# A change to a kernel

A Trainium2 kernel in raw Bass. Each change is traced through the code before it is run; then its result is given, and at the end why.

## The inputs

From the reference program:

~~~python
D_MODEL = 1024
BATCH = 1
SEQ = 1024
DEPTH = 1
N_MLA_HEADS = 4
MLA_NOPE_DIM = 64
MLA_ROPE_DIM = 32
MLA_QK_DIM = MLA_NOPE_DIM + MLA_ROPE_DIM
MLA_V_DIM = 64
MLA_Q_RANK = 384
MLA_KV_RANK = 256
MLA_WIDTH = N_MLA_HEADS * MLA_V_DIM
N_FOX_HEADS = 4
FOX_HEAD_DIM = 64
FOX_WIDTH = N_FOX_HEADS * FOX_HEAD_DIM
FOX_FORGET_BIAS_INIT = 3.0
S5_GROUPS = 16
S5_GROUP_CH = 16
S5_STATE = 64
S5_WIDTH = S5_GROUPS * S5_GROUP_CH
N_BRANCHES = 3
BRANCH_WIDTH = 256
D_FF = 2816
CONV_WIDTH = 3
Q_BLOCK = 128
ROPE_THETA = 10000.0
NORM_EPS = 1e-6
NEG_INF = -1e30
IN_WIDTHS = (MLA_Q_RANK, MLA_KV_RANK, MLA_ROPE_DIM,
             FOX_WIDTH, FOX_WIDTH, FOX_WIDTH, N_FOX_HEADS,
             S5_WIDTH, N_BRANCHES * D_MODEL)
D_IN = sum(IN_WIDTHS)
kernel_name = "hybrid_mla_fox_s5_gated_trunk"
~~~

The reference program's inputs, by name, type and shape:

~~~text
x: float32 [1, 1024, 1024]
positions: int32 [1, 1024]
attn_norm_g: float32 [1, 1024]
w_in: float32 [1, 1024, 4772]
q_lat_norm_g: float32 [1, 384]
w_uq: float32 [1, 384, 4, 96]
kv_lat_norm_g: float32 [1, 256]
w_ukv: float32 [1, 256, 4, 128]
mla_q_norm_g: float32 [1, 96]
mla_k_norm_g: float32 [1, 96]
fox_q_norm_g: float32 [1, 64]
fox_k_norm_g: float32 [1, 64]
fox_f_bias: float32 [1, 4]
s5_lambda_re: float32 [1, 16, 64]
s5_lambda_im: float32 [1, 16, 64]
s5_b_re: float32 [1, 16, 64, 16]
s5_b_im: float32 [1, 16, 64, 16]
s5_c_re: float32 [1, 16, 16, 64]
s5_c_im: float32 [1, 16, 16, 64]
s5_d: float32 [1, 16, 16]
s5_log_step: float32 [1, 16]
s5_w_glu: float32 [1, 256, 256]
s5_b_glu: float32 [1, 256]
w_branch: float32 [1, 3, 256, 1024]
w_out: float32 [1, 1024, 1024]
ffn_norm_g: float32 [1, 1024]
w_up: float32 [1, 1024, 5632]
ffn_conv_w: float32 [1, 3, 5632]
w_down: float32 [1, 2816, 1024]
~~~

## The kernel

This version passes the check below. Parts that the changes do not touch are left out, as marked.

~~~python
from contextlib import ExitStack
import math
import numpy as np
import concourse.bass as bass
from concourse import mybir
F32 = mybir.dt.float32
F32R = mybir.dt.float32r
BF16 = mybir.dt.bfloat16
I32 = mybir.dt.int32
ALU = mybir.AluOpType
ACT = mybir.ActivationFunctionType
AX = mybir.AxisListType
P = 128
T, D, KD = 1024, 1024, 8
TT = T // P
BANK = 512
Q_RANK, KV_RANK = 384, 256
H, NOPE, ROPE = 4, 64, 32
QK = NOPE + ROPE
VD = 64
FH, FD = 4, 64
GR, GC, ST = 16, 16, 64
# ... lines 23 to 25 left out
EPS = 1e-6
# ... lines 27 to 31 left out
C_F = C_FQ + 768
C_U = C_F + FH
# ... lines 34 to 53 left out
def cols(tensor, off, *dims):
    n = math.prod(dims)
    ap = tensor[:, off:off + n]
    if len(dims) == 1:
        return ap
    names = "abcd"[:len(dims)]
    return ap.rearrange(f"p ({' '.join(names)}) -> p {' '.join(names)}",
                        **{k: v for k, v in zip(names[1:], dims[1:])})
def setup(nc, ctx, ins):
# ... lines 63 to 76 left out
    m.R = m.sb("split_arena", [P, RW], F32R)
    r_at = nc.sbuf_base - 4 * RW
    m.F = m.sb("plain_arena", [P, FW], F32)
    f_at = nc.sbuf_base - 4 * FW
    def plain_in_r(name, off, n):
        return nc.alloc_sbuf_tensor_at(name, [P, n], F32, offset=r_at + 4 * off)[:]
    def split_in_f(name, off, n):
        return nc.alloc_sbuf_tensor_at(name, [P, n], F32R, offset=f_at + 4 * off)[:]
    m.plain_in_r, m.split_in_f = plain_in_r, split_in_f
# ... lines 86 to 89 left out
    m.vecs = m.sb("vecs", [P, 3 * P])
# ... lines 91 to 101 left out
    m.dve_step, m.pool_step = (Chain(ctx.enter_context(nc.semaphore(n))) for n in ("dve_step", "pool_step"))
# ... lines 103 to 105 left out
    m.scr_act = nc.dram_tensor("scr_act", (FF // P, P, T), F32, kind="Internal").ap()
    m.scr_lat = nc.dram_tensor("scr_lat", (P, TT * 672), F32, kind="Internal").ap()
# ... lines 108 to 110 left out
class NormAndTurn:
# ... lines 112 to 114 left out
        self.sq_done, self.ms_done, self.rstd_done, self.scaled, self.turned, self.hi_done, self.done = (
            m.sem(f"{tag}_{n}") for n in ("sq", "ms", "rstd", "scaled", "turned", "hi", "lo"))
        self.ssq, self.rstd, self.expo = m.stat[:, 0:TT], m.stat[:, 8:8 + TT], m.stat[:, 16:16 + TT]
# ... lines 118 to 146 left out
    def turn(self, pe, fills):
        for n in fills:
            half, k = divmod(n, KD)
            if k == 0:
                pe.wait_ge(self.scaled, 4 * half + 4)
# ... lines 152 to 163 left out
    def lo(self, dve, fills):
        for n in fills:
            half, k = divmod(n, KD)
            cut = slice(half * BANK, (half + 1) * BANK)
# ... lines 168 to 170 left out
def stage_load_norm_project(m):
    nc = m.nc
# ... lines 173 to 199 stand in the diff
    w_hi_done, w_lo_done, prod, out_act, out_dve = (m.sem(n) for n in ("pw_hi", "pw_lo", "p_prod", "p_act", "p_dve"))
    m.lat_out, m.u_out = m.sem("lat_out"), m.sem("u_out")
    lat_ssq, lat_expo, lat_rstd = m.stat[:, 24:40], m.stat[:, 40:56], m.statb[:, 0:2 * TT]
    lat_parts = ((0, Q_RANK), (Q_RANK, Q_RANK + KV_RANK))
    lat_sq, lat_ms, lat_rstd_done, lat_normed = (m.sem(f"p_lat_{n}") for n in ("sq", "ms", "rstd", "normed"))
# ... lines 205 to 209 left out
    pair_mm, pair_copied, pair_added, b_sums, sums_made, sum_hi, sum_lo = (
        m.sem(f"pair_{n}") for n in ("mm", "copied", "added", "b_sums", "sums_made", "sum_hi", "sum_lo"))
    def part(a, tokens, inner):
# ... lines 213 to 224 left out
        return 8 * (1, 7, 6, 5).index(j) + 2 * t + 2
    def adds(block, t=3):
# ... lines 227 to 238 stand in the diff
        return sum(len(pieces(i // TT, i % TT)) for i in range(n % 2, n + 1, 2))
    LAST = (nch - 1) * TT
# ... lines 241 to 248 stand in the diff
    fb, flat = m.rowg[:, 320:324], lambda a: a.rearrange("p t h -> p (t h)")
    sq_done, ms_done, rstd_done, fox_const, z_done, e_done, log_done, sum_done = (
        m.sem(f"fox_{n}") for n in ("sq", "ms", "rstd", "const", "z", "e", "log", "sum"))
    scaled = m.fox_scaled = m.sem("fox_scaled")
    m.fox_bias = m.sem("fox_bias")
    m.fox_gain = [m.colv[:, 155 + i:156 + i] for i in range(2)]
    m.prod_all = lambda eng: eng.wait_ge(prod, tiles)
    m.gate_fill = GateFill(m, GATE_PLAN)
# ... lines 257 to 264 stand in the diff
        for i in range(4):
            sp.dma_start(nrm.rows[:, i, :], m.ins["x"][0, i * P:(i + 1) * P, :]).then_inc(x_in[i], 16)
        n = chunks[0][1]
        for (a, b), done in zip(FIRST, first_in):
            sp.dma_start(raw[0][:, a:b, 0:n], w_src[:, a:b, 0:n]).then_inc(done, 16)
# ... lines 270 to 272 left out
        at = 0
# ... lines 274 to 277 left out
        for i, v in enumerate((m.ins["fox_q_norm_g"], m.ins["fox_k_norm_g"])):
            sp.dma_start(m.colv[0:FD, 155 + i:156 + i], v[0].rearrange("(d o) -> d o", o=1)).then_inc(row_in, 16)
# ... lines 280 to 288 left out
        sp.wait_ge(w_lo_done, b_split(2))
# ... lines 290 to 307 stand in the diff
        m.pool_step(nc.gpsimd.memset(m.ident[:], 0.0))
        m.pool_step(nc.gpsimd.affine_select(out=m.ident[:], in_=m.ident[:], compare_op=ALU.not_equal, fill=1.0,
                                            base=0, pattern=[[-1, P]], channel_multiplier=1))
        m.pool_step(nc.gpsimd.tensor_copy(m.identb[:], m.ident[:]))
        m.pool_step(nc.gpsimd.memset(m.maskb[:], 0.0))
        nc.gpsimd.affine_select(out=m.maskb[:], in_=m.maskb[:], compare_op=ALU.is_ge, fill=NEG,
                                base=0, pattern=[[-1, P]], channel_multiplier=1).then_inc(const, 1)
        pool.wait_ge(const, 1)
        nrm.powers(pool)
        m.pool_step(nc.gpsimd.memset(lat_expo, -0.5))
        pool.wait_ge(vec_turned, 1)
        for i in range(2):
            ssq_part, expo_part, rstd_part = (a.rearrange("p (n t) -> p n t", n=2)[:, :, 4 * i:4 * i + 4] for a in (lat_ssq, lat_expo, lat_rstd))
            pool.wait_ge(lat_ms, i + 1)
            nc.gpsimd.tensor_tensor(rstd_part, ssq_part, expo_part, ALU.pow).then_inc(lat_rstd_done, 1)
        pool.wait_ge(w_lo_done, b_split(6))
        m.pool_step(nc.gpsimd.memset(flat(half_power), -0.5))
# ... lines 325 to 340 stand in the diff
        pe.wait_ge(vec_in, 96)
        for j in range(CONV):
            nc.tensor.transpose(m.ps[:, 5, j * P:j * P + 44], m.vecs[0:44, j * P:(j + 1) * P], m.ident[0:44, 0:44])
        nc.tensor.transpose(m.ps[:, 5, 3 * P:3 * P + 67], m.vecs[0:67, 0:P], m.ident[0:67, 0:67]).then_inc(vec_turned, 1)
        def product(c, t, k, bank):
            width = chunks[c][1]
            hi, lo = (a[:, k, t * P:(t + 1) * P] for a in (m.h_hi, m.h_lo))
            wh, wl = w_hi[c % 2][:, k, 0:width], w_lo[c % 2][:, k, 0:width]
# ... lines 349 to 356 left out
        for half in range(2):
# ... lines 358 to 391 left out
        for t in range(TT):
# ... lines 393 to 397 left out
            for k in range(KD):
                if t == 0 and k % HALF == 0:
                    pe.wait_ge(w_lo_done, b_split(6) + 1 + k // HALF)
# ... lines 401 to 406 left out
        pe.wait_ge(out_act, copied(LAST + 4))
        pe.wait_ge(out_dve, copied(LAST + 5))
    def scalar(act):
# ... lines 410 to 412 left out
        at = 44
        for v in (m.ins["attn_norm_g"], m.ins["ffn_norm_g"], m.ins["q_lat_norm_g"], m.ins["kv_lat_norm_g"], m.ins["s5_b_glu"]):
            n = v.shape[1] // P
            act.dma_start(m.vecs[at:at + n, 0:P], v[0].rearrange("(r c) -> r c", c=P)).then_inc(vec_in, 16)
            at += n
        def split(c, half):
            if c == 0:
                act.wait_ge(raw_in[1], 16)
                src = raw[1]
# ... lines 422 to 428 stand in the diff
                act.wait_ge(raw_in[RAW_OF[n]], {0: 16, 1: 32, 6: 16}[n])
# ... lines 430 to 433 left out
            nc.scalar.activation(b_hi[1 - n % 2], quarter[RAW_OF[n]], ACT.Copy).then_inc(w_hi_done, 1)
        def sum_high(z, made, after, parts):
            act.wait_ge(sums_made, made)
            act.wait_ge(*after)
            for to, src in parts:
                nc.scalar.activation(to, src, ACT.Copy).then_inc(sum_hi, 1)
        def copy_block(j, tokens, half):
            for t in range(4):
                act.wait_ge(pair_mm, mm_of(j, t))
                for to, first, width in pair_pieces(half, 4 * tokens + t):
                    nc.scalar.activation(to, m.ps[:, PAIR_BANK[j] + t, first:first + width], ACT.Copy).then_inc(pair_copied, 1)
                yield
        def split_first(i):
            (a, b), n = FIRST[i], chunks[0][1]
            act.wait_ge(first_in[i], 16)
            nc.scalar.activation(w_hi[0][:, a:b, 0:n], raw[0][:, a:b, 0:n], ACT.Copy).then_inc(w_hi_done, 1)
        def lat_squares(t):
            act.wait_ge((out_act, out_dve)[t % 2], copied(t))
            act.wait_ge(pair_added, adds((t // 4, 0), t % 4))
            for i, (a, b) in enumerate(lat_parts):
# ... lines 454 to 466 stand in the diff
        split_first(0)
# ... lines 468 to 485 left out
        def pair():
# ... lines 487 to 508 left out
            for t in range(4):
                next(p5)
                if t < 3:
# ... lines 512 to 518 stand in the diff
            if n % 2 == 0:
# ... lines 520 to 544 stand in the diff
            step(V.tensor_tensor(s1, e, den, ALU.mult))
            step(V.tensor_tensor(s2, s1, s1, ALU.mult))
            step(V.tensor_scalar(acc, s2, 2.0 / 17, 2.0 / 15, ALU.mult, ALU.add))
            for k in (13, 11, 9, 7, 5, 3, 1):
                step(V.tensor_tensor(acc, acc, s2, ALU.mult))
                step(V.tensor_scalar(acc, acc, 2.0 / k, None, ALU.add))
            step(V.tensor_tensor(acc, acc, s1, ALU.mult))
            V.scalar_tensor_tensor(out=z, in0=z, scalar=0.0, in1=acc, op0=ALU.min, op1=ALU.subtract).then_inc(log_done, 1)
        def forget_sums():
# ... lines 554 to 559 left out
            q_hi, q_lo = (a[:, :, 0:FH, FD + 2 * FH + i] for i, a in ((0, aug_r), (1, m.aug)))
            k_hi, k_lo = (a[:, :, FH, FD + i:FD + 2 * FH:2] for i, a in ((0, aug_r), (1, m.aug)))
            step(V.tensor_copy(q_hi, cum))
# ... lines 563 to 582 stand in the diff
            dve.wait_ge(w_hi_done, b_split(n))
            V.tensor_tensor(b_lo[1 - n % 2], quarter[RAW_OF[n]], f32(b_hi[1 - n % 2]), ALU.subtract).then_inc(w_lo_done, 1)
        def b_sum(n, to, x, y, op):
            if n:
                dve.wait_ge(b_sums, n)
            V.tensor_tensor(quarter[to], quarter[x], quarter[y], op).then_inc(b_sums, 1)
        a11, a12, a21, a22 = ([f32(part(a, t, i)) for a in (m.h_hi, m.h_lo)] for t in range(2) for i in range(2))
        def first_sum():
            dve.wait_ge(nrm.done, 2 * KD)
            for cut, to in ((slice(0, 2), spare), (slice(2, 4), s_sum[1][:, 2:4])):
                step(V.tensor_tensor(to, a11[0][:, cut], a21[0][:, cut], ALU.subtract))
                step(V.tensor_tensor(to, to, a11[1][:, cut], ALU.add))
                ins = V.tensor_tensor(to, to, a21[1][:, cut], ALU.subtract)
# ... lines 596 to 636 left out
        def pair():
# ... lines 638 to 667 left out
            split(1, 0), split(1, 1)
            add_block(5, 1, 1, 3, 5)
# ... lines 670 to 677 stand in the diff
            nc.vector.tensor_tensor(w_lo[0][:, a:b, 0:n], raw[0][:, a:b, 0:n], f32(w_hi[0][:, a:b, 0:n]), ALU.subtract).then_inc(w_lo_done, 1)
        def norms(first, last):
            nrm.mean(dve, first)
            for i in range(first, last):
# ... lines 682 to 687 stand in the diff
        nc.vector.tensor_copy(m.colv[:, 132:155], m.ps[:, 5, 3 * P + 44:3 * P + 67]).then_inc(vec_done, 1)
# ... lines 689 to 711 left out
        for n in range(tiles):
            if n == 4:
                nrm.lo(dve, range(KD + 4, 2 * KD))
                first_sum()
                dve.wait_ge(raw_in[1], 48)
# ... lines 717 to 750 stand in the diff
class GateFill:
    PER_HALF = 3 * KD
    def __init__(self, m, plan):
# ... lines 754 to 756 left out
        at = 2 * KD * T
        self.raw, self.stage = cols(m.F, 17920, KD, P), cols(m.F, 17408, BANK)
        at += 12 * T
        self.w_hi = [cols(m.R, at + 2 * i * T, KD, P) for i in range(2)]
        self.w_lo = [cols(m.R, at + (2 * i + 1) * T, KD, P) for i in range(2)]
        self.w_in, self.hi, self.lo, self.half_mm, self.out, self.stored = (
            m.lasting_sem(f"gate_{n}") for n in ("w_in", "hi", "lo", "mm", "out", "stored"))
        self.at = {"pe": 0, "act": 0}
        self.copied = self.split = self.loaded = self.saved = 0
        self.w_src = m.ins["w_in"][0].rearrange("(k p) n -> p k n", p=P)
    def load(self, sp):
        u, self.loaded = self.loaded, self.loaded + 1
        if u < self.count:
            d, n = divmod(u, 3)
            if u:
                sp.wait_ge(self.lo, u)
            sp.dma_start(self.raw, self.w_src[:, :, C_G + n * D + d * P:C_G + n * D + (d + 1) * P]).then_inc(self.w_in, 16)
# ... lines 774 to 785 left out
    def tensor(self, pe, n):
        m, nc = self.m, self.m.nc
        for i in range(self.at["pe"], self.at["pe"] + n):
# ... lines 789 to 797 left out
            src = (m.h_hi, m.h_lo, m.h_hi)[which]
# ... lines 799 to 830 left out
    def gpsimd(self, pool, n):
        for u in range(self.split, min(self.split + n, self.count)):
            pool.wait_ge(self.hi, u + 1)
            self.m.nc.gpsimd.tensor_tensor(self.w_lo[u % 2], self.raw, f32(self.w_hi[u % 2]), ALU.subtract).then_inc(self.lo, 1)
        self.split += n
# ... lines 836 to 846 left out
FOX_FILL = [(14, 9), (4, 11), (2, 10), (0, 12), (0, 10), (0, 6), (8, 6), (8, 10)] + LATER_HEAD * (H - 2) + LAST_HEAD
# ... lines 848 to 855 left out
PAIRS = TT // 2
# ... lines 857 to 860 left out
class Attention:
# ... lines 862 to 873 left out
        self.S = [m.ps[:, 2 * i:2 * i + 2, :].rearrange("p b n -> p (b n)") for i in range(2)]
# ... lines 875 to 880 left out
        self.at = {f: n for n, f in enumerate(fills)}
# ... lines 882 to 885 left out
        which = {3: ("q", h + 1, 0), 5: ("q", h + 1, 1), 6: ("k", h + 1, 0), 7: ("k", h + 1, 1)}
# ... lines 887 to 904 left out
    def turn(self, pe, f):
# ... lines 906 to 913 left out
        else:
# ... lines 915 to 919 left out
            src = self.q_of if what == "q" else self.k_of
# ... lines 921 to 930 left out
        S = self.S[s % 2]
# ... lines 932 to 939 left out
    def values(self, pe, n):
# ... lines 941 to 950 left out
        last = 2 * p + 1
        for j in range(last + 1):
            tiles, to = (slice(first, second + 1, second - first), o) if j < last else (slice(second, second + 1), o[:, 1:2, :])
# ... lines 954 to 992 left out
    def place(self, f):
# ... lines 994 to 998 left out
        what, h, half = x
        to = self.q_t if what == "q" else self.k_t
# ... lines 1001 to 1011 left out
        (hi, _), src = self.place(f)
        gain = self.gain["qk".index(x[0])] if self.gain and x[0] in "qk" else 1.0
        self.m.nc.scalar.activation(hi, src, ACT.Copy, scale=gain).then_inc(self.hi, 1)
# ... lines 1015 to 1025 left out
        h, half = divmod(g, 2)
# ... lines 1027 to 1030 left out
        h, half, main, other = self.out_rows(g)
# ... lines 1032 to 1036 left out
        h, half, _, _ = self.out_rows(g)
# ... lines 1038 to 1079 left out
        S, least, mask = self.S[b][:, 0:keys], self.nmax[:, b:b + 1], self.mask_of(s)
# ... lines 1081 to 1087 left out
        V = self.m.nc.vector
# ... lines 1089 to 1093 left out
        (hi, lo), src = self.place(f)
        dve.wait_ge(self.hi, f + 1)
        what = self.fills[f][0]
        if self.gain and what in "qk":
# ... lines 1098 to 1102 left out
        h, half, main, _ = self.out_rows(g)
# ... lines 1104 to 1107 left out
        h, half, _, _ = self.out_rows(g)
# ... lines 1109 to 1112 left out
    def vector(self, dve, between=lambda dve: None, second=lambda what: None):
        for f in self.first_fills():
            self.split_lo(dve, f)
        between(dve)
        self.maximum(dve, 0)
        self.maximum(dve, 1)
        second("q")
        for s in range(ATT_STEPS + 1):
            h, i = divmod(s, TT)
            last = h + 1 >= H
            if s < ATT_STEPS:
                self.norm(dve, s)
            if i == 7 and not last:
                self.maximum(dve, s + 1)
            if s:
                for f in self.fills_of("p", s - 1):
                    self.split_lo(dve, f)
            if self.later:
                self.later(dve, s, True)
            if s + 2 < ATT_STEPS and i != 6:
                self.maximum(dve, s + 2)
            if s == 0:
                second("k")
            if s < ATT_STEPS:
                for f in self.qk_fills(s):
                    self.split_lo(dve, f)
            if s % 4 == 1 and s > 4:
                self.out_sum(dve, s // 4 - 1)
            if s % 4 == 2 and s > 4:
                self.out_lo(dve, s // 4 - 1)
            if self.later:
                self.later(dve, s, False)
        g = ATT_STEPS // 4 - 1
        self.out_sum(dve, g)
        self.out_lo(dve, g)
class PairedScores(Attention):
# ... lines 1149 to 1181 left out
        keys, at = (i + 1) * P, slice(i * P, (i + 1) * P)
        S = self.S[s % 2]
# ... lines 1184 to 1195 left out
        cut, bank = slice(x[2] * BANK, (x[2] + 1) * BANK), self.m.ps[:, 4 + f % 2, :]
# ... lines 1197 to 1209 left out
        (hi, _), src = self.place(f)
        gain = self.gain_of(f, KR if x[0] == "q" else FD)
        self.m.nc.scalar.activation(hi, src, ACT.Copy, scale=gain).then_inc(self.hi, 1)
# ... lines 1213 to 1222 left out
        (hi, lo), src = self.place(f)
# ... lines 1224 to 1226 left out
    def copy_q(self, pool, h, half):
        cut = slice(half * BANK, (half + 1) * BANK)
        pool.wait_ge(self.hi, self.at["q", h, half] + 1)
        self.m.nc.gpsimd.tensor_copy(self.q_both[0:FD, cut], f32(self.q_high[0:FD, cut])).then_inc(self.q_copied, 1)
def stage_fox(m):
    nc = m.nc
    aug = m.aug
    W0 = 2 * KD * T
    q_t = [cols(m.R, W0 + i * T, T) for i in range(2)]
    vv = [cols(m.R, W0 + 4 * T + h * T, TT, 2 * VD) for h in range(H)]
    k_t = [cols(m.R, W0 + 10 * T + i * T, T) for i in range(2)]
# ... lines 1238 to 1240 left out
    m.br_hi = cols(m.R, W0, 6, T)
    m.br_lo = cols(m.R, W0 + 6 * T, 6, T)
# ... lines 1243 to 1250 stand in the diff
        pe.wait_ge(v_lo, h + 1)
    fill = m.gate_fill
    bias_turned, bias_in_place = m.sem("fox_bias_turned"), m.sem("fox_bias_in_place")
    att = PairedScores(m, q_t, k_t, bias_in_place, vv, q_t, k_t, p_buf, pt, osum, 1, ready, fill, FOX_FILL, m.fox_gain, v_ready)
    att.mask_rows = ((2, m.bf16_in_r("fox_mask", W0 + 3 * T + BANK, T)),)
    bias_rows = m.ps[0:KR - FD, 1:3, :].rearrange("p b n -> p (b n)")
    att.first_bias = lambda act: bias_copy(act, 0)
    def sync(sp):
        fill.store(sp, 0)
        fill.load(sp)
        fill.store(sp, 1)
# ... lines 1262 to 1268 stand in the diff
            hi, lo = value_halves(vv, h)
            pool.wait_ge(v_hi, h + 1)
            nc.gpsimd.tensor_tensor(lo, fv[:, :, h, :], f32(hi), ALU.subtract).then_inc(v_lo, 1)
        made = OPENING[1]
        for s in range(ATT_STEPS):
            ahead, behind = FOX_FILL[s]
            made += ahead
            for f in att.qk_fills(s):
                what, h, half = att.fills[f]
                if what == "q":
                    fill.gpsimd(pool, min(FOX_UNITS + 1, fill.begun(made)) - fill.split)
                    att.copy_q(pool, h, half)
            made += behind
        fill.gpsimd(pool, FOX_UNITS + 1 - fill.split)
    def bias_copy(act, half):
        act.wait_ge(bias_turned, 1)
        cut = slice(half * BANK, (half + 1) * BANK)
        nc.scalar.activation(k_t[1][FD:KR, cut], bias_rows[:, cut], ACT.Copy).then_inc(bias_in_place, 1)
# ... lines 1287 to 1293 left out
    def scalar(act):
        att.scalar(act, second_bias, values)
        fill.copy_made(act)
    def tensor(pe):
        pe.wait_ge(m.fox_bias, 2)
        pe.wait_ge(m.fox_aug_ready, 1)
        for t in range(TT):
            tr = nc.tensor.transpose(m.ps[0:KR - FD, 1 + t // 4, t % 4 * P:(t % 4 + 1) * P], aug[:, t, FH, FD:KR], m.ident[:])
# ... lines 1302 to 1308 stand in the diff
PI_A = 6.28125
# ... lines 1310 to 1313 left out
def reduced(nc, step, ang, turns, absang):
    V = nc.vector
    step(V.tensor_scalar(turns, ang, 1.0 / TWO_PI, ROUND, ALU.mult, ALU.add))
    step(V.tensor_scalar(turns, turns, ROUND, None, ALU.subtract))
    for part in (PI_A, PI_B, PI_C):
        step(V.scalar_tensor_tensor(out=ang, in0=turns, scalar=-part, in1=ang, op0=ALU.mult, op1=ALU.add))
    step(V.tensor_scalar(ang, ang, PI32, -PI32, ALU.min, ALU.max))
    step(V.scalar_tensor_tensor(out=absang, in0=ang, scalar=-1.0, in1=ang, op0=ALU.mult, op1=ALU.min))
    return V.tensor_scalar(absang, absang, math.pi / 2, None, ALU.add)
def stage_mla(m, proj, fox, fox_att):
    nc = m.nc
    past_scope, past = m.held_by, m.scope()
    lat = cols(m.F, 0, TT, 672)
    W0 = 2 * KD * T
# ... lines 1328 to 1331 left out
    w_lo = [cols(m.split_in_f(f"mla_w_lo{i}", at, r * n), 0, r, n) for i, (at, r, n) in enumerate(((15360, 3, H * QK), (16512, 1, 512), (6608, 1, 512)))]
    w_hi = [cols(m.R, W0 + 10 * T, 3, H * QK)] + [cols(m.R, W0 + at, 1, H * 2 * NOPE) for at in (7 * T, 7 * T + 512)]
# ... lines 1334 to 1353 left out
    rstd = m.stat[:, 0:64].rearrange("p (f n t h) -> p f n t h", f=2, n=2, h=H)
    gq, gk = m.rowg[:, 0:QK], m.rowg[:, QK:2 * QK]
    lat_in, w_in, pos_in, const, pos_t, ms_done, rstd_done, ang_done, rope_done, w_hi_done, w_lo_done, filled, lat_hi_done, lat_lo_done, q_prod, kv_prod, q_out, kv_out, k_out, v_hi, prep = (
# ... lines 1357 to 1372 left out
    def scale(which, h, half, V=nc.vector, step=m.dve_step):
        a, g = ((k, gk), (q, gq))[which]
        if half is None:
            x, r = a[:, :, h, :].rearrange("p (f t) d -> p f t d", f=2), rstd[:, :, which, :, h].unsqueeze(3).to_broadcast([P, 2, PAIRS, QK])
            tiles = slice(0, TT)
        else:
            tiles = slice(PAIRS * half, PAIRS * (half + 1))
# ... lines 1380 to 1383 left out
    def rope(which, h, tiles, sn, cs, tmp, V=nc.vector, step=m.dve_step):
# ... lines 1385 to 1398 left out
        for which in (1, 0):
# ... lines 1400 to 1408 left out
        for h, which, turned in LATER[s]:
# ... lines 1410 to 1415 left out
    att = Attention(m, "mlaa", QK, lambda h, t: q[:, t, h, :], lambda h, t: k[:, t, h, :],
                    vv, q_t, k_t, p_buf, pt, osum, 0, ready, fill, MLA_FILL, gain, None, m.statb, rows_ready, later)
    att.mask_rows = ((2, m.bf16_in_r("mla_mask0", W0 + BANK, T)), (2 * TT, m.bf16_in_r("mla_mask1", W0 + T + BANK, T)))
# ... lines 1419 to 1427 left out
    def lat_cut(f):
        return slice(f % 2 * BANK, (f % 2 + 1) * BANK)
    flat_lat = lat.rearrange("p a b -> p (a b)")
    EARLY = 6 * 672
    def load_lat(sp, late):
        part = slice(EARLY, TT * 672) if late else slice(0, EARLY)
        sp.dma_start(flat_lat[:, part], m.scr_lat[:, part]).then_inc(lat_in, 16)
    def load_values_w(sp, r):
        sp.dma_start(w_raw[1 + r][:, 0, :], m.ins["w_ukv"][0, r * P:(r + 1) * P].rearrange("p h d -> p (h d)")).then_inc((w_in, last_w_in)[r], 16)
# ... lines 1437 to 1443 stand in the diff
        fill.sync(sp, 1)
# ... lines 1445 to 1467 left out
    def gpsimd(pool):
        proj.gpsimd(pool)
        fox.gpsimd(pool)
        fill.gpsimd(pool, 1)
        pool.wait_ge(fox_att.o_lo, FH)
        nc.gpsimd.memset(expo, -0.5).then_inc(const, 1)
        for j, f in enumerate(INV_FREQ):
            nc.gpsimd.memset(inv_freq[:, j:j + 1], f).then_inc(const, 1)
        pool.wait_ge(const, 1 + len(INV_FREQ))
        fill.gpsimd(pool, 1)
        pool.wait_ge(ms_done, 1)
        nc.gpsimd.tensor_tensor(m.stat[:, 0:32], m.stat[:, 0:32], expo, ALU.pow).then_inc(rstd_done, 1)
        pool.wait_ge(ms_done, 2)
        by_head, power = (a.rearrange("p (c h) -> p c h", h=H) for a in (m.stat[:, 32:64], expo))
        nc.gpsimd.tensor_tensor(by_head[:, :, 0:1], by_head[:, :, 0:1], power[:, :, 0:1], ALU.pow).then_inc(rstd_done, 1)
        m.pool_step.on(pool)
        pool.wait_ge(q_prod, TT)
        att.make_mask(pool, 0)
        pool.wait_ge(prep, 1)
        fill.gpsimd(pool, 1)
        nc.gpsimd.tensor_tensor(by_head[:, :, 1:H], by_head[:, :, 1:H], power[:, :, 1:H], ALU.pow).then_inc(rstd_done, 1)
        pool.wait_ge(att.normed, 2)
        fill.gpsimd(pool, 1)
        m.pool_step.on(pool)
        pool.wait_ge(rstd_done, 3)
        pool.wait_ge(k_out, 3)
        pool.wait_ge(q_out, TT)
        for h in range(2, H):
            later_head(pool, h)
            fill.gpsimd(pool, 1)
        pool.wait_ge(att.pv, PAIRS)
        att.make_mask(pool, 1)
        fill.gpsimd(pool, MLA_UNITS - 4 - (H - 2))
# ... lines 1501 to 1589 left out
    def vector(dve):
        proj.vector(dve)
        fox.vector(dve)
        step = m.dve_step.on(dve)
        V = nc.vector
# ... lines 1595 to 1623 left out
        def square_sums(t):
# ... lines 1625 to 1628 left out
            if at == PAIRS - 1:
                dve.wait_ge(sq_read, 2 * t + 2)
                part = kr_ssq[:, half * PAIRS:(half + 1) * PAIRS].unsqueeze(2).to_broadcast([P, PAIRS, H])
                step(V.tensor_tensor(sums[half][:, 0], sums[half][:, 0], part, ALU.add))
                part = m.stat[:, 32 * half:32 * half + 32]
# ... lines 1634 to 1648 left out
        def first_head(which, half):
            tiles = slice(PAIRS * half, PAIRS * (half + 1))
# ... lines 1651 to 1668 left out
def s5(m, past, mla_att):
# ... lines 1670 to 1692 left out
    at = [16640]
# ... lines 1694 to 1756 left out
    def gpsimd(pool):
        pool.wait_ge(m.s5_rows_in, 48)
        pool.wait_ge(mla_att.o_lo, H)
        nc.gpsimd.iota(ki.bitcast(I32), pattern=[[1, 9]], base=0, channel_multiplier=0).then_inc(s["cst"], 1)
        nc.gpsimd.iota(cidx.bitcast(I32), pattern=[[1, NCH]], base=0, channel_multiplier=0).then_inc(s["cst"], 1)
        pool.wait_ge(s["cst"], 2)
        nc.gpsimd.tensor_copy(ki, ki.bitcast(I32)).then_inc(s["cst"], 1)
        fill.gpsimd(pool, 1)
        pool.wait_ge(s["row_t"], 1)
        nc.gpsimd.tensor_copy(cidx_keep, cidx.bitcast(I32)).then_inc(s["cst"], 1)
        pool.wait_ge(s["u_in"], 16 * CH)
        pool.wait_ge(s["ang9"], 2)
        nc.gpsimd.tensor_copy(u, u_steps.rearrange("p s g h -> p g s h")).then_inc(s["u_sorted"], 1)
        fill.gpsimd(pool, S5_UNITS - 2)
# ... lines 1771 to 1817 left out
        I = m.ident
# ... lines 1819 to 1896 left out
    def vector(dve):
        step = m.dve_step.on(dve)
        V = nc.vector
# ... lines 1900 to 1975 left out
        for n, f in enumerate(BANK_ORDER):
            dve.wait_ge(s["k_ps"], 2 * (n // 2 + 1))
            o = kk[:, groups_of(f), :]
            src = ps[:, f, :].rearrange("p (g n) -> p g n", g=4)
# ... lines 1980 to 2035 left out
class UpProjection:
# ... lines 2037 to 2040 left out
    PAIRS = FF // P
# ... lines 2042 to 2051 left out
        self.raw = [cols(m.F, 16896, 2, 2, HK, P), cols(m.plain_in_r("up_raw1", 28672, 2 * T), 0, 2, 2, HK, P)]
# ... lines 2053 to 2066 left out
        self.src = m.ins["w_up"][0].rearrange("(h k p) n -> p h k n", p=P, h=2)
# ... lines 2068 to 2070 left out
    def load(self, sp, i):
        for g in range(2):
            at = g * FF + i * P
            sp.dma_start(self.raw[i % 2][:, g], self.src[:, :, :, at:at + P]).then_inc(self.w_in[i % 2], 16)
# ... lines 2075 to 2077 left out
    def plain(self, j, i):
        raw = self.raw[i % 2]
# ... lines 2080 to 2114 left out
        at = 44 * j + g * self.PAIRS + i
# ... lines 2116 to 2132 left out
    def weight_sums_first(self, dve, i):
        V, raw = self.m.nc.vector, self.raw[i % 2]
# ... lines 2135 to 2138 left out
        V.scalar_tensor_tensor(out=self.s[0], in0=raw[:, 1, 0], scalar=-1.0, in1=raw[:, 1, 1], op0=ALU.mult, op1=ALU.subtract).then_inc(self.s_done[1], 1)
        dve.wait_ge(self.s_done[1], i + 1)
        V.scalar_tensor_tensor(out=self.s[1], in0=self.s[0], scalar=-1.0, in1=raw[:, 0, 0], op0=ALU.mult, op1=ALU.subtract).then_inc(self.s_done[2], 1)
    def weight_sums_second(self, dve, i):
        V, raw = self.m.nc.vector, self.raw[i % 2]
# ... lines 2144 to 2167 left out
        V = self.m.nc.vector
        dve.wait_ge((self.scaled_g, self.scaled_v)[g], i + 1)
        V.scalar_tensor_tensor(out=c[:, 1:], in0=up[:, 0:T - 1], scalar=self.tap(1, g, i), in1=c[:, 1:], op0=ALU.mult, op1=ALU.add).then_inc(self.mid, 1)
        self.mids += 1
        dve.wait_ge(self.mid, self.mids)
        V.scalar_tensor_tensor(out=c[:, 2:], in0=up[:, 0:T - 2], scalar=self.tap(0, g, i), in1=c[:, 2:], op0=ALU.mult,
                               op1=ALU.add).then_inc((self.conv_g, self.conv_v)[g], 1)
# ... lines 2175 to 2195 left out
class DownProjection:
    ORDER = (2, 1, 7, 6, 4, 5, 3)
    HF = FF // P // 2
# ... lines 2199 to 2203 left out
    EARLY = 4
    F0 = RW
    def __init__(self, m, up, row_trips):
# ... lines 2207 to 2210 left out
        H = self.HF * BANK
        self.at = {"a21": 0, "b12": H, "b22": 2 * H, "a11": 3 * H, "b11": 4 * H, "a22": 5 * H}
# ... lines 2213 to 2217 left out
        self.hi, self.lo, self.mm, self.summed, self.copied, self.added, self.last, self.saved = (
            m.sem(f"down_{n}") for n in ("hi", "lo", "mm", "summed", "copied", "added", "last", "saved"))
        order = [x for n in range(self.STEPS) for x in self.sums_at(n)]
        self.made = {x: n + 1 for n, x in enumerate(order)}
    def sums_at(self, n):
        HF, C = self.HF, self.CHUNKS
        out = []
        for what, first, per, count in (("s3", 19, 2, C), ("t3", 20, 2, C), ("t2", 28, 2, C), ("s2", 29, 2, C), ("t4", 41, 1, HF),
                                        ("s1", 50, 2, C), ("t1", 51, 2, C), ("s4", 63, 1, HF)):
# ... lines 2227 to 2236 left out
        at = {x: y + k * BANK for x, y in self.at.items()}
# ... lines 2238 to 2259 left out
        to = self.all[:, self.slot(j, k):self.slot(j, k) + BANK]
# ... lines 2261 to 2264 left out
        src = self.m.scr_act[f][:, 0:BANK] if features else self.m.ins["w_down"][0, f * P:(f + 1) * P, 0:BANK]
# ... lines 2266 to 2272 left out
        to = [self.chunk(name, c)[:, 0:n * BANK].rearrange("p (f n) -> p f n", n=BANK) for name in ("a21", "b12")]
# ... lines 2274 to 2276 left out
        half, other = int(name[1 if name[0] == "b" else 2]) - 1, int(name[2 if name[0] == "b" else 1]) - 1
        f, n = half * self.HF + 2 * c, min(2, self.HF - 2 * c)
        cut = slice(other * BANK, (other + 1) * BANK)
# ... lines 2280 to 2305 left out
        to = self.m.ins["out"][0, r * BANK:(r + 1) * BANK, c * BANK:(c + 1) * BANK].rearrange("(t p) n -> p t n", p=P)
# ... lines 2307 to 2342 left out
    def sum(self, dve, what, c):
        V, Q = self.m.nc.vector, self.chunk
        last = min(2 * c + 1, self.HF - 1)
        if what == "s3":
            dve.wait_ge(self.res_in[c], 16 + 80)
            dve.wait_ge(self.lo, self.step_of(1, last) + 1)
            ins = V.tensor_tensor(Q("a11", c), Q("a11", c), Q("a21", c), ALU.subtract)
        elif what == "t3":
            dve.wait_ge(self.res_in[c], 16 + 80)
            ins = V.tensor_tensor(Q("b12", c), Q("b22", c), Q("b12", c), ALU.subtract)
        elif what == "t2":
            dve.wait_ge(self.summed, self.made["t3", c])
            dve.wait_ge(self.lo, self.step_of(1, last) + 1)
            ins = V.tensor_tensor(Q("b11", c), Q("b12", c), Q("b11", c), ALU.add)
        elif what == "s2":
            dve.wait_ge(self.res_in[c], 16 + 96)
            dve.wait_ge(self.lo, self.step_of(7, last) + 1)
            ins = V.tensor_tensor(Q("a11", c), Q("a22", c), Q("a11", c), ALU.subtract)
# ... lines 2361 to 2415 left out
    def step(self, pe, n):
        nc, HF, FT = self.m.nc, self.HF, 2 * self.HF
        j, k = self.ORDER[n // HF], n % HF
        if k == 0:
            if j == 2:
                pe.wait_ge(self.up.c12, FT - 1)
                pe.wait_ge(self.up.c11, FT - 1)
            elif j == 1:
                pe.wait_ge(self.up.c11, FT)
                pe.wait_ge(self.up.c21, FT)
                pe.wait_ge(self.up.c12, FT)
            elif j in (7, 4):
                pe.wait_ge(self.copied, {7: 2, 4: 4}[j])
            else:
                pe.wait_ge(self.added, {6: 4, 5: 6, 3: 10}[j])
        pe.wait_ge(self.lo, n + 1)
        i = self.pair(n)[1]
        (a_hi, b_hi), (a_lo, b_lo) = ((h[n % 3][:, i, :], h[n % 3][:, 1 - i, :]) for h in (self.hi_of, self.lo_of))
        for t in range(4):
            cut = slice(t * P, (t + 1) * P)
            o = self.m.ps[:, self.BANKS[j][t], :]
            nc.tensor.matmul(o, a_hi[:, cut], b_hi, start=(k == 0 and j in self.OPENS), stop=False, skip_group_check=True)
            nc.tensor.matmul(o, a_hi[:, cut], b_lo, start=False, stop=False, skip_group_check=True)
            mm = nc.tensor.matmul(o, a_lo[:, cut], b_hi, start=False, stop=(k == HF - 1), skip_group_check=True)
            if n == self.STEPS - 1:
                mm.then_inc(self.last, 1)
            elif t == 3:
                mm.then_inc(self.mm, 1)
# ... lines 2444 to 2453 left out
    raw = [cols(m.F, at, 2, P) for at in (8192, 8448, 17920)]
    READY = 3
    part = [cols(m.F, 10752 + i * T, T) for i in range(NB)]
# ... lines 2457 to 2463 left out
    w_hi = [cols(m.R, at, 2, P) for at in w_at]
    w_lo = [cols(m.R, at + 2 * P, 2, P) for at in w_at]
# ... lines 2466 to 3121 left out
~~~

## The check

Each version is built for the chip and then run in the instruction-level simulator with its race detector on. The run must end, and the outputs must be finite and agree with the reference within bounds. A version can fail by a data race, a semaphore race, a deadlock, NaN or inf, wrong values, a read of memory that it has not written, or a refusal by the build. The simulator fills memory that was never written with NaN and refuses most reads of bytes that still belong to an earlier tile.

## Change 1, to the kernel above

~~~diff
--- before.py
+++ after.py
@@ -173,27 +173,29 @@
     vec_in, row_in, vec_turned, vec_done, const = (m.sem(n) for n in ("vec_in", "row_in", "vec_turned", "vec_done", "const"))
     nrm = NormAndTurn(m, "attn", m.g_attn, lambda i: cols(m.R, 31744, D), cols(m.F, 0, TT, D))
     x_in = [m.sem(f"x_in{i}") for i in range(TT)]
-    chunks = [(0, 428), (852, 424)]
-    PAIR = (428, 1276)
-    NW, PW = 428, 424
+    chunks = [(0, 420), (C_U, GR * GC)]
+    PAIR = (420, 932)
+    NW, PW, UW = 420, BANK, GR * GC
+    ROW = 448
     HALF = KD // 2
     m.lat = cols(m.F, 0, TT, 672)
     m.fqk = cols(m.F, 5376, TT, 512)
     m.fvf = cols(m.F, 5376 + 4096, TT, 260)
     m.u = cols(m.F, 11552, TT, GR * GC)
-    RAW_AT = (13600, 13600 + HALF * NW, 13600 + 2 * HALF * NW)
-    raw = [cols(m.F, at, HALF, n) for at, n in zip(RAW_AT, (NW, NW, PW))]
+    RAW_AT = (13600, 15648, 11552)
+    raw = [cols(m.F, at, HALF, NW) for at in RAW_AT[:2]]
+    raw_u = [cols(m.F, at, HALF, UW) for at in RAW_AT[:2]]
     quarter = [cols(m.F, at, HALF, PW) for at in RAW_AT]
     W0 = 2 * KD * T
     S_AT = (W0, W0 + 2 * HALF * BANK)
     B_AT = (S_AT[1] + 2 * HALF * BANK, S_AT[1] + 2 * HALF * BANK + 2 * HALF * PW)
-    SPARE = 31744
     s_hi, s_lo = ([cols(m.R, at + e * HALF * BANK, HALF, BANK) for at in S_AT] for e in range(2))
     s_sum = [cols(m.plain_in_r(f"pair_sum{i}", at + HALF * BANK, HALF * BANK), 0, HALF, BANK) for i, at in enumerate(S_AT)]
-    spare = cols(m.plain_in_r("pair_spare", SPARE, 2 * BANK), 0, 2, BANK)
+    spare = cols(m.F, 17696, 2, BANK)
+    lat_junk = m.vecs[:, P:3 * P].bitcast(BF16)
     b_hi, b_lo = ([cols(m.R, at + e * HALF * PW, HALF, PW) for at in B_AT] for e in range(2))
-    w_hi = [cols(m.R, W0, KD, NW), cols(m.R, S_AT[0], KD, PW)]
-    w_lo = [cols(m.R, W0 + KD * NW, KD, NW), cols(m.R, B_AT[0], KD, PW)]
+    w_hi = [cols(m.R, W0, KD, ROW)[:, :, 0:NW], cols(m.R, S_AT[0], KD, UW)]
+    w_lo = [cols(m.R, W0 + KD * ROW, KD, ROW)[:, :, 0:NW], cols(m.R, B_AT[0], KD, UW)]
     raw_in = [m.sem(f"pw_in{i}") for i in range(3)]
     FIRST = ((0, 1), (1, 2), (2, 4))
     first_in = [m.sem(f"pw_first_in{i}") for i in range(len(FIRST))]
@@ -227,12 +229,12 @@
         return 8 * ((0, 0), (1, 0), (1, 1), (0, 1)).index(block) + 2 * t + 2
     def pair_pieces(half, t):
         if half == 0:
-            return [(m.lat[:, t, 428:672], 0, 244), (m.fqk[:, t, 0:180], 244, 180)]
-        return [(m.fvf[:, t, 92:260], 0, 168), (m.u[:, t, :], 168, 256)]
+            return [(m.lat[:, t, 420:672], 0, 252), (m.fqk[:, t, 0:260], 252, 260)]
+        return [(m.fqk[:, t, 260:512], 0, 252), (m.fvf[:, t, :], 252, 260)]
     def pieces(c, t):
         if c == 0:
-            return [(m.lat[:, t, 0:428], 0, 428)]
-        return [(m.fqk[:, t, 180:512], 0, 332), (m.fvf[:, t, 0:92], 332, 92)]
+            return [(m.lat[:, t, 0:420], 0, 420)]
+        return [(m.u[:, t, :], 0, UW)]
     nch = len(chunks)
     tiles = nch * TT
     def copied(n):
@@ -241,8 +243,9 @@
     m.aug = cols(m.F, 0, TT, 2 * FH, KR)
     aug_r = cols(m.split_in_f("fox_aug", 0, TT * 2 * FH * KR), 0, TT, 2 * FH, KR)
     aug_ready = m.sem("fox_aug_ready")
+    FOX_ORDER = (4, 5, 6, 7, 0, 1, 2, 3)
     ndim = 2 * FH
-    sq = [cols(m.plain_in_r(f"fox_sq{i}", 31744 + i * BANK, BANK), 0, ndim, FD) for i in range(2)]
+    sq = [cols(m.F, 14624 + i * BANK, ndim, FD) for i in range(2)]
     ssq, rstd = m.stat[:, 0:TT * ndim], m.statb[:, 0:TT * ndim]
     z, e, den, s1, s2, acc, tot, pre, cum, ez, half_power = (cols(m.F, 17008 + 32 * i, TT, FH) for i in range(11))
     ones, upper = m.cidx[:, 0:P], m.vecs[:, 0:P]
@@ -257,8 +260,12 @@
     def sync(sp):
         def weights(c, half):
             first, n = chunks[c]
-            to = (raw, quarter)[c][half]
+            to = (raw, raw_u)[c][half]
             sp.dma_start(to, w_src[:, HALF * half:HALF * half + HALF, first:first + n]).then_inc(raw_in[half], 16)
+        def store_lat(half):
+            sp.wait_ge(lat_normed, TT * (half + 1))
+            cut = slice(half * TT // 2 * 672, (half + 1) * TT // 2 * 672)
+            sp.dma_start(m.scr_lat[:, cut], m.lat[:, 4 * half:4 * half + 4, :].rearrange("p a b -> p (a b)")).then_inc(m.lat_out, 16)
         def load_quarter(inner, half, place):
             first = PAIR[half]
             sp.dma_start(quarter[place], w_src[:, HALF * inner:HALF * inner + HALF, first:first + PW]).then_inc(raw_in[place], 16)
@@ -290,18 +297,20 @@
         load_quarter(1, 0, 1)
         sp.wait_ge(w_lo_done, b_split(4))
         weights(1, 1)
+        store_lat(0)
         sp.wait_ge(w_lo_done, b_split(5))
         weights(1, 0)
         sp.wait_ge(w_lo_done, b_split(6))
         m.gate_fill.load(sp)
-        sp.wait_ge(lat_normed, 2 * TT)
-        sp.dma_start(m.scr_lat, m.lat.rearrange("p a b -> p (a b)")).then_inc(m.lat_out, 16)
-        sp.wait_ge(pair_added, adds((0, 1)))
+        store_lat(1)
+        m.gate_fill.load(sp)
+        sp.wait_ge(out_act, copied(tiles - 2))
+        sp.wait_ge(out_dve, copied(tiles - 1))
         sp.dma_start(m.scr_u.rearrange("(t p) c -> p t c", p=P), m.u).then_inc(m.u_out, 16)
-        m.gate_fill.load(sp)
-    def fox_power(pool, t):
+    def fox_power(pool, n):
+        t = FOX_ORDER[n]
         at = slice(t * ndim, (t + 1) * ndim)
-        pool.wait_ge(ms_done, t + 1)
+        pool.wait_ge(ms_done, n + 1)
         nc.gpsimd.tensor_tensor(rstd[:, at], ssq[:, at], flat(half_power)[:, 0:ndim], ALU.pow).then_inc(rstd_done, 1)
     def gpsimd(pool):
         m.pool_step.on(pool)
@@ -325,16 +334,17 @@
         m.pool_step(nc.gpsimd.memset(ones, 1.0))
         nc.gpsimd.affine_select(out=upper, in_=ones, compare_op=ALU.is_ge, fill=0.0, base=0,
                                 pattern=[[1, P]], channel_multiplier=-1).then_inc(fox_const, 1)
-        pool.wait_ge(m.lat_out, 16)
+        for n in range(4):
+            fox_power(pool, n)
+        m.gate_fill.gpsimd(pool, 1)
+        pool.wait_ge(m.lat_out, 32)
         nc.gpsimd.memset(m.aug[:, :, FH, FD + 2 * FH:KR], 1.0).then_inc(aug_ready, 1)
         nc.gpsimd.memset(m.aug[:, :, 0:FH, FD:FD + 2 * FH], 0.0).then_inc(aug_ready, 1)
         pool.wait_ge(aug_ready, 2)
         for h in range(FH):
             nc.gpsimd.memset(m.aug[:, :, h, FD + 2 * h:FD + 2 * h + 2], 1.0).then_inc(aug_ready, 1)
-        for t in range(TT - 1):
-            fox_power(pool, t)
-            if t == 3:
-                m.gate_fill.gpsimd(pool, 1)
+        for n in range(4, TT):
+            fox_power(pool, n)
     def tensor(pe):
         pe.wait_ge(const, 1)
         nrm.keep_busy(WARM)
@@ -422,7 +432,7 @@
             else:
                 act.wait_ge(raw_in[half], (32, 80)[half])
                 act.wait_ge(pair_mm, mm_of(5))
-                src = quarter[half]
+                src = raw_u[half]
             nc.scalar.activation(w_hi[c][:, HALF * half:HALF * half + HALF, :], src, ACT.Copy).then_inc(w_hi_done, 1)
         def split_b(n):
             if n in (0, 1, 6):
@@ -454,13 +464,14 @@
                 n = 2 * t + i
                 if n:
                     act.wait_ge(lat_sq, n)
-                nc.scalar.activation(cols(m.R, 31360, b - a), m.lat[:, t, a:b], ACT.Square,
+                nc.scalar.activation(lat_junk[:, 0:b - a], m.lat[:, t, a:b], ACT.Square,
                                      accum_out=lat_ssq[:, i * TT + t:i * TT + t + 1]).then_inc(lat_sq, 1)
-        def fox_square(t):
-            act.wait_ge((out_act, out_dve)[t % 2], copied(LAST + t))
-            if t >= 2:
-                act.wait_ge(ms_done, t - 1)
-            nc.scalar.activation(sq[t % 2].rearrange("p g d -> p (g d)"), m.fqk[:, t, :], ACT.Square).then_inc(sq_done, 1)
+        def fox_square(n):
+            t = FOX_ORDER[n]
+            act.wait_ge(pair_added, adds((t // 4, 1), t % 4))
+            if n >= 2:
+                act.wait_ge(ms_done, n - 1)
+            nc.scalar.activation(sq[n % 2].rearrange("p g d -> p (g d)"), m.fqk[:, t, :], ACT.Square).then_inc(sq_done, 1)
         for i in range(4):
             act.wait_ge(x_in[i], 16)
             nrm.square(act, i)
@@ -512,7 +523,10 @@
                     lat_squares(4 + t)
             split(1, 0), split(1, 1)
             lat_squares(7)
-            act.wait_ge(pair_added, adds((0, 1)))
+            for n in range(4):
+                fox_square(n)
+            act.wait_ge(z_done, 1)
+            nc.scalar.activation(e, ez, ACT.Exp).then_inc(e_done, 1)
         for n in range(tiles):
             if n == 4:
                 nrm.hi(act, range(KD + 4, 2 * KD))
@@ -520,25 +534,23 @@
                 act.wait_ge(prod, n + 1)
                 for to, first, width in pieces(n // TT, n % TT):
                     nc.scalar.activation(to, m.ps[:, 4 + n % 4, first:first + width], ACT.Copy).then_inc(out_act, 1)
-            if n == LAST:
-                act.wait_ge(z_done, 1)
-                nc.scalar.activation(e, ez, ACT.Exp).then_inc(e_done, 1)
-            if n >= LAST:
-                fox_square(n - LAST)
-            if n == tiles - 6:
+            if LAST <= n < LAST + 4:
+                fox_square(n - LAST + 4)
+            if n == LAST + 1:
                 m.gate_fill.split_hi(act, 0)
             if n == TT - 1:
                 pair()
     def vector(dve):
         step = m.dve_step.on(dve)
         V = nc.vector
-        def forget_logs():
+        def forget_gates():
             dve.wait_ge(row_in, 144)
             dve.wait_ge(pair_added, adds((0, 1)))
             step(V.memset(m.colv[FD:KR, 155:156], 1.0))
             step(V.tensor_scalar(m.colv[0:FD, 155:156], m.colv[0:FD, 155:156], float(FD) ** -0.5, None, ALU.mult))
             step(V.tensor_tensor(z, m.fvf[:, :, 256:260], fb.unsqueeze(1).to_broadcast([P, TT, FH]), ALU.add))
             V.scalar_tensor_tensor(out=ez, in0=z, scalar=-1.0, in1=z, op0=ALU.mult, op1=ALU.min).then_inc(z_done, 1)
+        def forget_logs():
             dve.wait_ge(e_done, 1)
             step(V.tensor_scalar(den, e, 2.0, None, ALU.add))
             step(V.reciprocal(den, den))
@@ -563,20 +575,22 @@
             step(V.tensor_scalar(k_hi, cum, -1.0, None, ALU.mult))
             V.tensor_tensor(q_lo, cum, f32(q_hi), ALU.subtract).then_inc(m.fox_bias, 1)
             V.scalar_tensor_tensor(out=k_lo, in0=cum, scalar=-1.0, in1=f32(k_hi), op0=ALU.mult, op1=ALU.subtract).then_inc(m.fox_bias, 1)
-        def fox_sums(t):
+        def fox_sums(n):
+            t = FOX_ORDER[n]
             part = ssq[:, t * ndim:(t + 1) * ndim]
-            dve.wait_ge(sq_done, t + 1)
-            step(V.tensor_reduce(part, sq[t % 2], AX.X, ALU.add))
+            dve.wait_ge(sq_done, n + 1)
+            step(V.tensor_reduce(part, sq[n % 2], AX.X, ALU.add))
             V.tensor_scalar(part, part, 1.0 / FD, EPS, ALU.mult, ALU.add).then_inc(ms_done, 1)
-        def fox_scale(t):
-            dve.wait_ge(rstd_done, t + 1)
-            if t == 0:
-                dve.wait_ge(m.lat_out, 16)
+        def fox_scale(n):
+            t = FOX_ORDER[n]
+            dve.wait_ge(rstd_done, n + 1)
+            if n == 0:
+                dve.wait_ge(m.lat_out, 32)
             V.tensor_tensor(m.aug[:, t, :, 0:FD], m.fqk[:, t, :].rearrange("p (g d) -> p g d", d=FD),
                             rstd[:, t * ndim:(t + 1) * ndim].unsqueeze(2).to_broadcast([P, ndim, FD]), ALU.mult).then_inc(scaled, 1)
         def split(c, half):
             dve.wait_ge(w_hi_done, FIRST_SPLITS if c == 0 else b_split(6) + 1 + half)
-            src = raw[1] if c == 0 else quarter[half]
+            src = raw[1] if c == 0 else raw_u[half]
             cut = slice(HALF * half, HALF * half + HALF)
             V.tensor_tensor(w_lo[c][:, cut, :], src, f32(w_hi[c][:, cut, :]), ALU.subtract).then_inc(w_lo_done, 1)
         def split_b(n):
@@ -670,8 +684,14 @@
             lat_means(1)
             add_block(3, 0, 1, 0, 5)
             lat_scales(1)
+            fox_sums(0)
             for t in range(1, 4):
                 add_block(3, 0, 1, t, 5)
+                if t < 3:
+                    fox_sums(t)
+            forget_gates()
+            fox_sums(3)
+            forget_logs()
         def split_first(i):
             (a, b), n = FIRST[i], chunks[0][1]
             dve.wait_ge(w_hi_done, i + 1)
@@ -682,6 +702,8 @@
                 if i + 1 < last:
                     nrm.mean(dve, i + 1)
                 nrm.scale(dve, i)
+        SUMS_AT = {LAST: (4,), LAST + 2: (5, 6), LAST + 4: (7,)}
+        SCALES_AT = {LAST + 2: (0, 1), LAST + 4: (2, 3, 4), LAST + 6: (5, 6, 7)}
         norms(0, 2)
         dve.wait_ge(vec_turned, 1)
         nc.vector.tensor_copy(m.conv_w, m.ps[:, 5, 0:3 * P].rearrange("p (j c) -> p j c", j=CONV)[:, :, 0:44]).then_inc(vec_done, 1)
@@ -717,34 +739,20 @@
                 dve.wait_ge(raw_in[2], 16)
                 b_sum(0, 1, 2, 1, ALU.subtract)
                 b_sum(1, 0, 1, 0, ALU.add)
-            if n > LAST:
-                fox_sums(n - LAST - 1)
-            if n > LAST + 1:
-                fox_scale(n - LAST - 2)
+            if n in SUMS_AT:
+                for i in SUMS_AT[n]:
+                    fox_sums(i)
+            if n in SCALES_AT:
+                for i in SCALES_AT[n]:
+                    fox_scale(i)
             if n % 2 == 1:
                 dve.wait_ge(prod, n + 1)
                 for to, first, width in pieces(n // TT, n % TT):
                     nc.vector.tensor_copy(to, m.ps[:, 4 + n % 4, first:first + width]).then_inc(out_dve, 1)
             if n == TT - 1:
                 pair()
-            if n == LAST:
-                forget_logs()
             if n == LAST + 5:
                 forget_sums()
-        fox_scale(TT - 2)
-    def fox_sums_last(dve):
-        t = TT - 1
-        last = ssq[:, t * ndim:(t + 1) * ndim]
-        dve.wait_ge(sq_done, TT)
-        m.dve_step(nc.vector.tensor_reduce(last, sq[t % 2], AX.X, ALU.add))
-        nc.vector.tensor_scalar(last, last, 1.0 / FD, EPS, ALU.mult, ALU.add).then_inc(ms_done, 1)
-    def fox_scale_last(dve):
-        t = TT - 1
-        dve.wait_ge(rstd_done, TT)
-        nc.vector.tensor_tensor(m.aug[:, t, :, 0:FD], m.fqk[:, t, :].rearrange("p (g d) -> p g d", d=FD),
-                                rstd[:, t * ndim:(t + 1) * ndim].unsqueeze(2).to_broadcast([P, ndim, FD]), ALU.mult).then_inc(scaled, 1)
-    m.fox_last_sums, m.fox_last_scale = fox_sums_last, fox_scale_last
-    m.fox_last_power = lambda pool: fox_power(pool, TT - 1)
     m.fox_aug_ready = aug_ready
     return Programs(scalar, vector, tensor, gpsimd, sync)
 WARM, BUSY = 14, (0, 2, 5, 2, 5)
@@ -1243,8 +1251,8 @@
     v_hi, v_lo = m.sem("fox_v_hi"), m.sem("fox_v_lo")
     fv = m.fvf[:, :, 0:H * VD].rearrange("p j (h d) -> p j h d", h=H)
     def ready(pe, what, half):
-        pe.wait_ge(m.fox_scaled, 4 * half + 4)
         if half == 0:
+            pe.wait_ge(m.fox_scaled, TT)
             pe.wait_ge(m.fox_bias, 2)
             pe.wait_ge(m.fox_aug_ready, 2 + FH)
     def v_ready(pe, h):
@@ -1262,7 +1270,6 @@
         fill.sync(sp, FOX_UNITS - 2)
     def gpsimd(pool):
         att.copy_q(pool, 0, 0)
-        m.fox_last_power(pool)
         att.make_mask(pool, 0)
         pool.wait_ge(m.fox_scaled, TT)
         for h in range(H):
@@ -1302,7 +1309,7 @@
         tr.then_inc(bias_turned, 1)
         att.tensor(pe)
     def vector(dve):
-        att.vector(dve, m.fox_last_sums, lambda what: m.fox_last_scale(dve) if what == "q" else None)
+        att.vector(dve)
     return Programs(scalar, vector, tensor, gpsimd, sync), att
 INV_FREQ = [float(f) for f in (np.float32(10000.0) ** (-np.arange(0, ROPE, 2, dtype=np.float32) / np.float32(ROPE)))]
 TWO_PI = 2 * math.pi
@@ -1437,7 +1444,7 @@
     def sync(sp):
         proj.sync(sp)
         fox.sync(sp)
-        sp.wait_ge(m.lat_out, 16)
+        sp.wait_ge(m.lat_out, 32)
         sp.wait_ge(fox_att.turned, fox_att.at["k", H - 1, 1] + 1)
         load_lat(sp, 0)
         sp.dma_start(pos_i.bitcast(I32)[0:TT, :], m.ins["positions"][0].rearrange("(i p) -> i p", p=P)).then_inc(pos_in, 16)
~~~

### Trace

**Step 1, inventory in diff order.**
- Geometry: chunks (0,420) and (C_U,256). PAIR becomes (420,932), PW 512, row pitch 448. `quarter[2]` moves to F 11552, `spare` to F 17696, and the latent junk output to `m.vecs` as BF16.
- `pair_pieces` and `pieces` are redrawn. `FOX_ORDER` is added and `sq` moves to F 14624.
- sync: `store_lat(0/1)` replaces one store. The u store waits on `out_act`/`out_dve` and follows the second gate load.
- gpsimd: four powers and a gate split precede the aug memsets, and the `lat_out` wait is 32.
- ACT: `raw_u`, junk target, `fox_square` reordered, Exp moved into `pair`, `split_hi` at tile 9.
- DVE: `forget_gates` is split off, sums 0..3 go into `pair`, tables `SUMS_AT` and `SCALES_AT` are added, the "last" helpers are removed.
- Fox: `ready` waits for TT once, and the three helper calls go. MLA: `lat_out` 32.

**Step 2, columns.** C_FQ = 672 and C_F = 672+768 = 1440, so C_U = 1444. Chunk 0 gives lat 0:420. PAIR half 0 covers 420..932: lat 252 + fqk 260 = 512. Half 1 covers 932..1444: fqk 260:512 (252) + fvf 260 = 512. Chunk 1 is u, 256. Every column is covered once, and a 512-wide product fills exactly one 2 KiB bank, which the Trainium skill's PSUM page allows.

**Step 3, arena R.** W0 = 16384. `w_hi[0]` spans W0+0..3584 and `w_lo[0]` W0+3584..7168. `first_sum` writes `s_sum[1][:, 2:4]` while chunk 0 still multiplies; that starts at W0+6144+1024 = W0+7168, so it just clears. B_AT is W0+8192 and W0+12288, ending at 32768, the same end as the norm junk at 31744. Does `b_lo[1]` (30720..32768) collide with that junk? `split_b(0)` on DVE follows the norms, whose means consume the squares. `w_hi[1]` is 2048 words in S_AT[0] and `w_lo[1]` 2048 in B_AT[0], each smaller than before with the same `mm_of(5)` wait.

**Step 4, arena F.** `quarter[0]` is 13600..15648, `quarter[1]` 15648..17696, `quarter[2]` 11552..13600 (exactly `m.u`), `spare` 17696..18720. `m.u` is now first written at tile 8, after `prod` 9. PE reaches that only after `w_lo_done` passes `b_split(6)`, hence after every quarter use.
`sq` (14624..15648) lies past `raw_u[0]` (13600..14624). The first square follows ACT `split(1, 0)`, which needs the DMA issued after `b_split(5)`, the same release that let the old full-width load overwrite `quarter[0]`.
z and companions (17008..17360) lie in `quarter[1]` past `raw_u[1]` (ends 16672). DVE writes `z` and `ez` at the end of `pair` and the others follow; the pool's half_power waits `b_split(6)`.

**Step 5.** Does the gate load (17920..18944) overwrite `spare` too early? It waits for `b_split(6)`. `spare` first holds an operand of product 7, early in (1,7,6,5), while split 6 reuses a b slot of split 4. The readers of `spare` stand in lines left out; nothing printed puts one after split 6.

**Step 6, junk.** `m.vecs[:, P:3 * P]` is 256 fp32 words, or 512 bf16, for at most 384 elements. PE transposes of those columns precede its products, and `lat_squares` follows `copied(t)`, so the old data has been read. `upper` uses 0:P. Writes chain on `lat_sq`. A BF16 junk output does not narrow `accum_out`; the ScalarE accumulator adds fp32 results. A width-changing `bitcast` is a builder matter that no printed line decides.

**Step 7, store_lat.** Each half carries 8 increments of `lat_normed`, so the thresholds are 8 and 16. Can `store_lat(0)` block `weights(1, 0)` in a cycle? DVE's half-0 scaling must precede its `split(1, 0)`. The lines from that split to `lat_scales(1)` are visible and contain no `lat_scales(0)`, so it stands before. No cycle. Both stores share `lat_out`, but the printed waits want 32, the full total; the DMA page's warning about intermediate counts is therefore respected.

**Step 8, pair by hand.** ACT square 0 waits `adds((1, 1), 0)` = 16+2 = 18, square 3 waits 24; DVE has finished block (1,1) before `lat_means(1)`. Squares 2 and 3 want `ms_done` 1 and 2. DVE: sums 0, add, sums 1, add, sums 2, add, gates, sums 3, logs. Sums 2 needs square 2, which needs sums 0: fine. Exp needs `z_done`, given before sums 3; sums 3 needs square 3, issued ahead of Exp; logs then waits `e_done`. It closes.

**Step 9, shared statistics.** `ssq` is stat 0:64, while `lat_ssq` is 24:40 and `lat_expo` 40:56. Sums 0 writes t=4, columns 32:40. It follows `lat_scales(1)`, whose input requires the second latent power, so the pool has finished reading. Powers 0..3 write statb 32:64, clear of `lat_rstd` 0:16; t=0 comes only at n=4, through a later `ms_done`.

**Step 10, tail.** n=8: sums 4 needs square 4, ACT tile 8. n=10: sums 5,6 need squares 5,6; square 6 wants `ms_done` 5, already given. Scales 0,1 need `lat_out` 32. n=12: sums 7, square 7 from tile 11; scales 2..4 need power 4, which follows the gate split, `hi` 1 from ACT tile 9. n=14: scales 5..7 need `rstd_done` 8, and `ms_done` 8 was given at n=12. `sq[n % 2]` is rewritten only after sums n-2. Eight sums and eight scales all run.

**Step 11, gate and u.** `split_hi` writes R 28672..29696, over `b_hi[1]`; ACT has passed `prod` 9, so the pair products are over. The second `load` waits `lo` 1, which the pool gives after powers 0..3 and `hi` 1, none needing sync beyond load 1. The u store waits `copied(14)` = 8 and `copied(15)` = 8, all sixteen pieces' increments in total.

**Step 12, removed waits.** `ready` at half 0 now wants `fox_scaled` 16, covering the reversed token order; half 1 is later on PE. No "last" helper is called any more. MLA's reload waits 32.

**Step 13, weighing.** No printed line gives a fault. The riskiest access is sums 0 over the latent statistics, closed by `lat_scales(1)` before it. The residue is the BF16 bitcast and the unseen readers of `spare` and `m.vecs`. The forecast is a pass.

Verdict before the run: it passes the check (chance of passing: 81 in 100).

### Result

The version passed the check. It also gave the right result on a Trainium2 chip.

## Why change 1 passed

A near version failed with a data race:

~~~text
RaceCondition: Single-core race (core 0)
WRITE(fox_sq0_52) without proper synchronization with prior op READ(split_arena) which is PE instruction #596, but this WRITE is only synchronized with PE instructions through #576.
Prior Instruction I-8154 :  PE Matmult out=[dt.float32@ps_set+2560:[[4096, 128], [1, 512]]] in=[dt.float32r@split_arena_set+31744:[[32768, 128], [1, 512]], dt.float32r@split_arena_set+21632:[[32768, 128], [1, 128]]] start_tensor_calc=False stop_tensor_calc=False tile_size=(128, 128) tile_position=(0, 0) 
[cut]
~~~

From that version to this one:

~~~diff
--- before.py
+++ after.py
@@ -246,5 +246,5 @@
     FOX_ORDER = (4, 5, 6, 7, 0, 1, 2, 3)
     ndim = 2 * FH
-    sq = [cols(m.plain_in_r(f"fox_sq{i}", 31744 + i * BANK, BANK), 0, ndim, FD) for i in range(2)]
+    sq = [cols(m.F, 14624 + i * BANK, ndim, FD) for i in range(2)]
     ssq, rstd = m.stat[:, 0:TT * ndim], m.statb[:, 0:TT * ndim]
     z, e, den, s1, s2, acc, tot, pre, cum, ez, half_power = (cols(m.F, 17008 + 32 * i, TT, FH) for i in range(11))
~~~

The place that could most easily break is the square scratch. With `PW` = 512, `B_AT[1]` is 28672, so `b_lo[1]` covers R 30720..32768. In the near version `sq[0]` lay at R 31744..32256, which is exactly row 2 of that operand. The message's matmul reads 512 words at `split_arena_set+31744`, with its stationary operand at 21632, inside `s_hi[1]` (20480..22528). It is likely a product on the slot that `split_b(6)` fills (`b_lo[1 - n % 2]`), the last one. `fox_square` now runs inside `pair` and waits for `adds((t // 4, 1), t % 4)`. At that place the write is ordered only through PE #576, while the read is #596.

The kernel before the change had `sq` at the same R address. There `PW` was 424, so `b_lo[1]` ended at 31360, and the squares began only at `LAST`.

The line `cols(m.F, 14624 + i * BANK, ndim, FD)` puts the scratch at F 14624..15648, where PE reads nothing in this stage. It starts where `raw_u[0]` (13600..14624) ends. `split(1, 0)` runs before the squares and waits for `raw_in[0]` at 32, whose load follows `b_split(5)`. The rule comes from the message: a write must be ordered after an earlier read of the same bytes.

The trace in hindsight. The forecast was right. Step 4 decided it: it placed `sq` between `raw_u[0]` and `quarter[1]` and named the load behind it. Step 3 had `b_lo[1]` at 30720..32768 but never asked what the squares in `pair` would have hit in R.
Step 12 is false: "`ready` at half 0 now wants `fox_scaled` 16". The line is `pe.wait_ge(m.fox_scaled, TT)`, and TT is 8, with eight increments.
Steps 5 and 7 leaned on left-out lines, for the readers of `spare` and the place of `lat_scales(0)`. The end of block (1,1) in step 8 is printed: `add_block(5, 1, 1, 3, 5)` stands just before `lat_means(1)`. The result settles the BF16 `bitcast` for the build, and the passing run showed no fault on `spare` or `m.vecs`.

To carry over. When a shared width grows and scratch writes move earlier, recompute the end of every operand in the arena and check each scratch address against the product still running at the new time, not only against those the wait covers.
